# A change to a kernel

A Trainium2 kernel in Tile. Each change is traced through the code before it is run; then its result is given, and at the end why.

## The inputs

From the reference program:

~~~python
D_MODEL = 1024
BATCH = 1
SEQ = 1024
DEPTH = 1
EPS = 1e-6
CHUNK = 128
GM_GROUPS = 8
GM_GROUP_DIM = 64
GM_WIDTH = GM_GROUPS * GM_GROUP_DIM
WINDOW = 128
Q_HEADS = 8
KV_HEADS = 2
Q_PER_KV = Q_HEADS // KV_HEADS
HEAD_DIM = 64
ATTN_WIDTH = Q_HEADS * HEAD_DIM
KV_WIDTH = KV_HEADS * HEAD_DIM
REL_BUCKETS = 32
REL_MAX_EXACT = REL_BUCKETS // 2
REL_MAX_DIST = 128
N_GROUPS_MOE = 4
EXPERTS_PER_GROUP = 4
N_EXPERTS = N_GROUPS_MOE * EXPERTS_PER_GROUP
TOP_K = 2
EXPERT_FF = 512
MASK_VALUE = -1e30
SPLIT_SIZES = (GM_WIDTH, GM_WIDTH, ATTN_WIDTH, KV_WIDTH, KV_WIDTH, D_MODEL, D_MODEL)
SPLIT_POINTS = tuple(int(v) for v in np.cumsum(SPLIT_SIZES)[:-1])
IN_WIDTH = int(sum(SPLIT_SIZES))
kernel_name = "hybrid_gmlp_swa_sink_hiermoe_block"
_drawn_inputs = setup_inputs
def setup_inputs(seed: int = 0) -> dict:
    key = jax.random.key(seed)
    ks = jax.random.split(key, 20)
    f32 = jnp.float32
    nrm = lambda k, shape, scale: jax.random.normal(k, shape, f32) * scale
    L = DEPTH
    return {
        "x": jax.random.normal(ks[0], (BATCH, SEQ, D_MODEL), f32),
        "attn_norm_g": 1.0 + nrm(ks[1], (L, D_MODEL), 0.02),
        "w_in": nrm(ks[2], (L, D_MODEL, IN_WIDTH), D_MODEL ** -0.5),
        "gm_v_norm_g": 1.0 + nrm(ks[3], (L, GM_WIDTH), 0.02),
        "gm_w_spatial": nrm(ks[4], (L, GM_GROUPS, CHUNK, CHUNK), CHUNK ** -0.5),
        "gm_b_spatial": 1.0 + nrm(ks[5], (L, GM_GROUPS, CHUNK), 0.02),
        "attn_sinks": nrm(ks[6], (L, Q_HEADS), 0.5),
        "rel_bias": nrm(ks[7], (REL_BUCKETS, Q_HEADS), 0.5),
        "w_proj_a": nrm(ks[8], (L, GM_WIDTH, D_MODEL), GM_WIDTH ** -0.5),
        "w_proj_b": nrm(ks[9], (L, ATTN_WIDTH, D_MODEL), ATTN_WIDTH ** -0.5),
        "w_out": nrm(ks[10], (L, D_MODEL, D_MODEL), D_MODEL ** -0.5),
        "ffn_norm_g": 1.0 + nrm(ks[11], (L, D_MODEL), 0.02),
        "router_group_w": nrm(ks[12], (L, D_MODEL, N_GROUPS_MOE), D_MODEL ** -0.5),
        "router_group_b": nrm(ks[13], (L, N_GROUPS_MOE), 0.01),
        "router_expert_w": nrm(ks[14], (L, N_GROUPS_MOE, D_MODEL, EXPERTS_PER_GROUP), D_MODEL ** -0.5),
        "router_expert_b": nrm(ks[15], (L, N_GROUPS_MOE, EXPERTS_PER_GROUP), 0.01),
        "expert_w_gate": nrm(ks[16], (L, N_EXPERTS, D_MODEL, EXPERT_FF), D_MODEL ** -0.5),
        "expert_w_up": nrm(ks[17], (L, N_EXPERTS, D_MODEL, EXPERT_FF), D_MODEL ** -0.5),
        "expert_w_down": nrm(ks[18], (L, N_EXPERTS, EXPERT_FF, D_MODEL), EXPERT_FF ** -0.5),
        "final_norm_g": 1.0 + nrm(ks[19], (D_MODEL,), 0.02),
    }
def setup_inputs(seed=0):
    import zlib
    import numpy as np
    out = dict(_drawn_inputs(seed))
    spreads = {}
    factors = {'attn_norm_g': 2.819,
     'gm_v_norm_g': 25.859,
     'gm_b_spatial': 14.624,
     'attn_sinks': 49.842,
     'router_group_b': 42.664,
     'router_expert_b': 64.0,
     'final_norm_g': 8.038,
     'ffn_norm_g': 8.0}
    for name, (base, spread) in spreads.items():
        noise = np.random.default_rng([zlib.crc32(name.encode()), seed]).standard_normal(out[name].shape)
        drawn = base * np.exp(spread * noise) if base else spread * noise
        out[name] = __import__('jax').numpy.asarray(drawn.astype(out[name].dtype))
    for name, factor in factors.items():
        out[name] = (out[name] * factor).astype(out[name].dtype)
    return out
~~~

## The kernel

This version passes the check below. Parts that the changes do not touch are left out, as marked.

~~~python
import math
from contextlib import ExitStack
import concourse.bass as bass
import concourse.tile as tile
from concourse import mybir
from concourse._compat import with_exitstack
from concourse.masks import make_identity
F32 = mybir.dt.float32
F32R = mybir.dt.float32r
BF16 = mybir.dt.bfloat16
I32 = mybir.dt.int32
AF = mybir.ActivationFunctionType
# ... lines 13 to 16 left out
P = 128
H = P // 2
S = 1024
D = 1024
KT = D // P
NT = S // P
HT = 4
HS = HT * P
NH = 8
HD = 64
GM = 512
# ... lines 28 to 31 left out
FK = FF // P
EPS = 1e-6
NEG = -1e30
CAP = S
XW = D + 8
NOWHERE = 1 << 20
C_U, C_V, C_Q, C_K, C_VV, C_GA, C_GB = 0, 512, 1024, 1536, 1664, 1792, 2816
RSQRT_C2 = (2.0 ** (-26 / 27), 2.0 ** (-8 / 9), 2.0 ** (-2 / 3))
# ... lines 40 to 45 stand in the diff
BESIDE = {("k", 1), ("k", 2), ("k", 3), ("f1", 5), ("f1", 7), ("y", 0), ("y", 1)}
POOL_LO = (8, 9, 10, 11)
RAW_FIRST = ("t4",) * 4 + ("raw", "raw", "yt", "hT", "early") + ("t4",) * 4 + ("yt", "early")
RAW_NEXT = ("raw",) * 2 + ("t4",) * 4 + ("rawp",) * 3
LOAD_AFTER = {
    **{g: (g + 9,) for g in range(4)}, 4: (15, 16), 5: (17, 18, 19), 6: (13,), 7: (), 8: (14,),
    **{g: (g + 11,) for g in range(9, 13)}, 13: (), 14: (),
}
# ... lines 54 to 57 left out
def kernel_body(
    ctx: ExitStack,
    tc: tile.TileContext,
    x: bass.AP,
    attn_norm_g: bass.AP,
    w_in: bass.AP,
# ... lines 64 to 66 left out
    attn_sinks: bass.AP,
# ... lines 68 to 72 left out
    router_group_w: bass.AP,
    router_group_b: bass.AP,
# ... lines 75 to 82 left out
    c_misc: bass.AP,
    out: bass.AP,
    dbg=None,
):
# ... lines 87 to 89 left out
    w_in = w_in[0]
# ... lines 91 to 98 left out
    h_d = dram.tile([S, D], F32, name="h_d")
    bias_d = dram.tile([NH, 384], F32, name="bias_d")
    const = ctx.enter_context(tc.tile_pool(name="const", bufs=1))
    small = ctx.enter_context(tc.tile_pool(name="small", bufs=2))
    rawp = ctx.enter_context(tc.tile_pool(name="rawp", bufs=3))
    ringp = ctx.enter_context(tc.tile_pool(name="ringp", bufs=5))
    t4 = ctx.enter_context(tc.tile_pool(name="t4", bufs=6))
    slots = ctx.enter_context(tc.tile_pool(name="slots", bufs=12))
    ps = ctx.enter_context(tc.tile_pool(name="ps", bufs=1, space=PSUM))
    def tmp4(shape, dt, name):
        t = t4.tile([P, XW], F32, tag="t4", name=name)
        n = math.prod(shape[1:])
        v = t[0 : shape[0], 0:n]
        if dt != F32:
            v = v.bitcast(dt)
        if len(shape) > 2:
            names = " ".join("abc"[: len(shape) - 1])
            v = v.rearrange(
                f"p ({names}) -> p {names}", **dict(zip("abc", shape[1:]))
            )
        return v
    t2_pool = []
    def tmp2(name):
        return t2_pool[-1].tile([P, 512], F32, tag="t2", bufs=len(t2_pool) + 1, name=name)
    def slot8(shape, dt, name):
        return slots.tile(shape, dt, tag="s8", name=name)
    def ps_mm(name):
        return ps.tile([P, 512], F32, tag="mm", bufs=4, name=name)
    def ps_tp(name):
        return ps.tile([P, 512], F32, tag="tp", bufs=2, name=name)
    def ps_sc(name):
        return ps.tile([P, 512], F32, tag="sc", bufs=2, name=name)
    ident = const.tile([P, P], F32, name="ident")
    make_identity(nc, ident)
    def split_hi_lo(hi, lo, src, scale=None):
        if scale is None:
            nc.scalar.activation(hi, src, AF.Copy)
            nc.vector.tensor_tensor(lo, src, hi, ALU.subtract)
        else:
            nc.scalar.activation(hi, src, AF.Copy, scale=scale)
            nc.vector.scalar_tensor_tensor(lo, src, scale, hi, ALU.mult, ALU.subtract)
    def granule(name, srcs, lo=nc.vector):
        raw = rawp.tile([P, 1024], F32, tag="raw", name=f"raw_{name}")
        for view, src in srcs:
            nc.sync.dma_start(view(raw), src)
        w = ringp.tile([P, 2, 1024], F32R, tag="w", name=f"w_{name}")
        nc.scalar.activation(w[:, 0, :], raw, AF.Copy)
        lo.tensor_tensor(w[:, 1, :], raw, w[:, 0, :], ALU.subtract)
        return w
    def mm3(acc, lhi, llo, rhi, rlo, start, stop):
# ... lines 149 to 154 stand in the diff
        z = y[:].bitcast(F32)
        for i, c2 in enumerate(RSQRT_C2):
            t = small.tile([P, n], F32, tag=f"rs_t{n}", name=f"{name}_t{i}")
            if n == 1:
                yield nc.vector.scalar_tensor_tensor(t, z, src, z, ALU.mult, ALU.mult)
            else:
                yield nc.vector.tensor_tensor(t, z, z, ALU.mult)
# ... lines 162 to 181 stand in the diff
            first_rows_of.append(
                nc.values_load(
                    base_i[0:1, p : p + 1], engines=[mybir.EngineType.SP],
                    min_val=0, max_val=(NE - 1) * CAP,
                )
            )
        return first_rows_of[p]
    class Granules:
# ... lines 190 to 192 left out
        def srcs(self, g):
            p, k = divmod(g, 12)
            if k < KT:
                rows = bass.ds(first_row(p) + k * P, P)
                return [(lambda r: r[:, 0:FF], wg[rows, :]), (lambda r: r[:, FF : 2 * FF], wu[rows, :])]
            return [(lambda r: r, wd[bass.ds(first_row(p) // 2 + (k - KT) * P, P), :])]
        def load(self, g):
            if g >= 12 * NE:
                return
            at = RAW_FIRST[g] if g < len(RAW_FIRST) else RAW_NEXT[g % 9]
            if at == "rawp":
                raw = rawp.tile([P, 1024], F32, tag="raw", name=f"raw_e{g}")[:]
            elif at == "t4":
                raw = tmp4([P, 1024], F32, f"raw_e{g}")
            elif at == "early":
                raw = early[0][:, 1, :]
            else:
                bufs = 2 if at == "raw" else 1
                raw = moe.tile([P, XW], F32, tag=at, bufs=bufs, name=f"raw_e{g}")[:, 0:1024]
            for view, src in self.srcs(g):
                nc.sync.dma_start(view(raw), src)
            self.raw[g] = raw
        def take(self, g):
# ... lines 216 to 218 left out
            else:
                w = slot8([P, 2, 1024], F32R, f"w_e{g}")
            self.split_tiles.append(w)
        def fill(self, g, pool_lo=(), later=None):
            w, k = self.split_tiles[g], g % 12
            raw, hi, low = self.raw[g], w[:, 0, :], w[:, 1, :]
            if k < KT:
                f = g2T[:, k : k + 1]
                nc.scalar.activation(hi, raw, AF.Copy, scale=f)
                def lo():
                    nc.vector.scalar_tensor_tensor(low, raw, f, hi, ALU.mult, ALU.subtract)
            else:
                nc.scalar.activation(hi, raw, AF.Copy)
                eng = nc.gpsimd if k in pool_lo else nc.vector
                def lo():
                    eng.tensor_tensor(low, raw, hi, ALU.subtract)
            if later is None:
                lo()
            else:
                later.append(lo)
        def split(self, g, *args, **kw):
            while len(self.split_tiles) <= g:
                self.take(len(self.split_tiles))
            self.fill(g, *args, **kw)
            for more in LOAD_AFTER.get(g, (g + 9,)):
                self.load(more)
    granules = Granules()
    early = []
# ... lines 247 to 268 stand in the diff
        nc.vector.tensor_tensor(rw, rw, g2T[:, :, None].to_broadcast([P, KT, 20]), ALU.mult)
        nc.gpsimd.memset(ones_b, 1.0)
        nc.gpsimd.affine_select(
            out=up_b, in_=ones_b, compare_op=ALU.is_gt, fill=0.0, base=0,
            pattern=[[1, P]], channel_multiplier=-1,
        )
        nc.gpsimd.memset(ecum, 0.0)
        nc.gpsimd.iota(ids, pattern=[[P, NT]], base=0, channel_multiplier=1)
# ... lines 277 to 281 left out
        slot = tmp4([P, P], I32, "slot")
        nc.gpsimd.iota(slot, pattern=[[1, P]], base=0, channel_multiplier=0)
        nc.vector.tensor_copy(islot, slot)
    nsinks = const.tile([P, NH], F32, name="nsinks")
    sinks = const.tile([P, NH], F32, name="sinks")
    rbias = const.tile([P, 20], F32, name="rbias")
    bsT = const.tile([P, NG], F32, name="bsT")
    rw = const.tile([P, KT, 20], F32, name="rw")
    misc = const.tile([P, 48], F32, name="misc")
    desc4 = misc[:, 0:4]
    ebase = misc[:, 16:32]
    rank_at = misc[:, 32:48]
    ones_b = const.tile([P, P], BF16, name="ones_b")
    up_b = const.tile([P, P], BF16, name="up_b")
    g2T = const.tile([P, KT], F32, name="g2T")
# ... lines 297 to 308 left out
    with ExitStack() as dctx:
        dense = dctx.enter_context(tc.tile_pool(name="dense", bufs=1))
        t2_pool.append(dense)
        k2 = [dense.tile([P, 5 * P], F32R, name=f"k2{g}") for g in range(2)]
        klo = dense.tile([P, 5 * P], F32R, name="klo")
        vt = dense.tile([P, 5, 2, P], F32R, name="vt")
        bias = dense.tile([P, NH, 2 * P], F32, name="bias")
        def setup_bias():
            rb = small.tile([32, NH], F32, tag="rb", bufs=1, name="rb")
            nc.scalar.dma_start(rb, rel_bias)
            bk = tmp4([32, 384], F32, "bk")
# ... lines 320 to 326 left out
            rs = []
# ... lines 328 to 353 left out
        def setup_ws(hf):
            wsT = slot8([P, 2, NG, P], F32R, f"wsT_{hf}")
            for hh in range(2):
                w = tmp4([P, 4, P], F32, f"ws{hh}_{hf}")
# ... lines 358 to 364 left out
                pt = ps_tp(f"ps_ws{hh}_{hf}")
                for g in range(4):
                    nc.tensor.transpose(pt[:, g * P : (g + 1) * P], w[:, g, :], ident)
                sl = slice(4 * hh, 4 * hh + 4)
                split_hi_lo(
                    wsT[:, 0, sl, :].rearrange("p g t -> p (g t)"),
                    wsT[:, 1, sl, :].rearrange("p g t -> p (g t)"), pt,
                )
            return wsT
        def load_gB(src, name):
            g = tmp4([P, D], F32, name)
            nc.scalar.dma_start(g, src.partition_broadcast(P))
            return g
        def proj_T(acc, w, xh):
            for k in range(KT):
                mm3(
                    acc, w[:, 0, k, :], w[:, 1, k, :], xh[0][k // 4][:, k % 4, :], xh[1][k // 4][:, k % 4, :],
                    k == 0, k == KT - 1,
                )
        def col_granule(name, c0):
            return granule(
                name,
                [(lambda r: r[:].rearrange("p (k c) -> p k c", c=P),
                  w_in[:, c0 : c0 + P].rearrange("(k p) c -> p k c", p=P))],
            )[:].rearrange("p s (k c) -> p s k c", c=P)
        def row_granule(name, src, c0, i, lo=nc.vector):
            g = granule(
                f"{name}{i}",
                [(lambda r: r[:].rearrange("p (k c) -> p k c", c=512),
                  src[2 * i * P : (2 * i + 2) * P, c0 : c0 + 512].rearrange("(k p) c -> p k c", p=P))],
                lo,
            )
            return g[:].rearrange("p s (k c) -> p s k c", c=512)
        def row_granules(name, src, c0):
            return [row_granule(name, src, c0, i) for i in range(4)]
        def proj_rows(acc, lhi, llo, gs):
# ... lines 401 to 491 stand in the diff
                gp = halves[g]
                nc.scalar.activation(k2[g][gp, P : 5 * P], acc[gp], AF.Copy)
                nc.vector.tensor_tensor(
                    klo[gp, P : 5 * P], acc[gp], k2[g][gp, P : 5 * P], ALU.subtract
                )
                nc.scalar.activation(k2[g][halves[1 - g], P : 5 * P], acc[gp], AF.Copy)
            w = col_granule(f"v_{hf}", C_VV)
            acc = ps_mm(f"ps_v_{hf}")
# ... lines 500 to 513 stand in the diff
                     w_in[:, C_Q + (4 * g + c) * HD : C_Q + (4 * g + c + 1) * HD].rearrange(
                         "(k p) d -> p k d", p=P))
                    for g in range(2)
                ]
# ... lines 518 to 523 stand in the diff
                        scale=HD ** -0.5,
                    )
            if hf == 0:
                reverse_bias(rs)
                setup_consts()
            wsT = setup_ws(hf)
            sv = slot8([P, HT, GM], F32, f"sv_{hf}")
            for g2 in range(NG // 2):
                pp = ps_mm(f"ps_sv_{hf}_{g2}")
                for j in range(2):
                    g = 2 * g2 + j
                    dsl = slice(g * HD, (g + 1) * HD)
                    mm3(
                        pp[:, j * 256 : (j + 1) * 256], wsT[:, 0, g, :], wsT[:, 1, g, :],
                        vln[0][:, :, dsl], vln[1][:, :, dsl], True, True,
# ... lines 539 to 546 left out
            gs = row_granules(f"gu_{hf}_", w_in, C_U)
            aT = [slot8([P, 4, HS], F32R, f"aT{i}_{hf}") for i in range(2)]
            for i in range(HT):
                acc = ps_mm(f"ps_gu_{hf}_{i}")
                proj_rows(
                    acc, lambda k: xh[0][k // 4][:, k % 4, tiles[i]],
                    lambda k: xh[1][k // 4][:, k % 4, tiles[i]], gs,
                )
                gu = tmp2(f"gu_{hf}_{i}")
                nc.scalar.activation(gu, acc, AF.Gelu_apprx_tanh)
                nc.vector.tensor_tensor(sv[:, i, :], sv[:, i, :], gu, ALU.mult)
                pt = ps_tp(f"ps_a_{hf}_{i}")
                for k in range(4):
                    nc.tensor.transpose(pt[:, k * P : (k + 1) * P], sv[:, i, k * P : (k + 1) * P], ident)
                sl = (slice(None), slice(None), tiles[i])
                split_hi_lo(aT[0][sl], aT[1][sl], pt[:].rearrange("p (k t) -> p k t", t=P))
            mg = [slot8([P, 4, HS], F32, f"mg{i}_{hf}") for i in range(2)]
            bT = [slot8([P, 4, HS], F32R, f"bT{i}_{hf}") for i in range(2)]
            def attn_probs(i, g):
# ... lines 566 to 570 left out
                gp = halves[g]
                sc = tmp4([P, 4, 2 * P], F32, f"sc_{n}_{g}")
                nm = small.tile([P, 4], F32, tag="nm", name=f"nm_{n}_{g}")
                den = small.tile([P, 4], F32, tag="den", name=f"den_{n}_{g}")
                for j in range(2):
# ... lines 576 to 580 left out
                    for c2 in range(2):
# ... lines 582 to 588 left out
                        nc.scalar.activation(
                            sc[:, c, 0:kw], sc[:, c, 0:kw], AF.Exp, bias=nm[:, c : c + 1], scale=-1.0,
                            accum_out=den[:, c : c + 1],
# ... lines 592 to 603 left out
            def attn_values(i, g, sc):
# ... lines 605 to 608 left out
                for kb in range(nk):
                    pt = ps_tp(f"ps_pt_{n}_{g}_{kb}")
# ... lines 611 to 627 left out
            def gate(br, j, c_gate):
                w = col_granule(f"g{br}{j}_{hf}", c_gate + j * P)
                acc = ps_mm(f"ps_g{br}{j}_{hf}")
# ... lines 631 to 633 left out
            def proj(br, j, wp, srcT):
                acc = ps_mm(f"ps_p{br}{j}_{hf}")
# ... lines 636 to 654 left out
            chains = [(i, g) for i in range(HT) for g in range(2)]
            live = []
            for j in range(KT):
# ... lines 658 to 664 left out
                acc = proj("a", j, wp, aT)
# ... lines 666 to 668 left out
            ms = [slot8([P, 2, KT, P], F32R, f"ms{i}_{hf}") for i in range(HT)]
            ths = [gate("b", 0, C_GB)[0]]
            attn_values(*live.pop(0))
            for j in range(KT):
# ... lines 673 to 677 left out
                acc = proj("b", j, wp, bT)
# ... lines 679 to 692 left out
            ssq = small.tile([P, 2, HT], F32, tag="ssq4", name=f"ssq4_{hf}")
            lg = small.tile([P, 2, HT, 20], F32, tag="lg", bufs=1, name=f"lg_{hf}")
            for nh in range(2):
                gs = row_granules(f"wo{nh}_{hf}_", w_out, nh * 512)
# ... lines 697 to 700 left out
                for i in range(HT):
                    acc = ps_mm(f"ps_o_{hf}_{nh}_{i}")
# ... lines 703 to 707 left out
                    last = hf == 1 and nh == 1
# ... lines 709 to 711 left out
                    if last and i == HT - 1:
                        region.enter_context(
                            tc.manual_schedule(
                                engines={mybir.EngineType.DVE, mybir.EngineType.Activation}
# ... lines 716 to 723 left out
                    else:
                        first = routed[i]
                        steps = route(
# ... lines 727 to 729 left out
                        if last and i == HT - 2:
                            while next(steps) != t0 + first:
                                pass
                            waiting = steps
                        else:
                            both = [waiting, steps] if last and i == HT - 1 else [steps]
# ... lines 736 to 740 left out
        def logits(n, nh, h, ssq):
            junk = tmp2(f"junk_{n}_{nh}")
            nc.scalar.activation(junk, h, AF.Square, accum_out=ssq)
            pt = ps_tp(f"ps_h_{n}_{nh}")
            for k in range(4):
                nc.tensor.transpose(pt[:, k * P : (k + 1) * P], h[:, k * P : (k + 1) * P], ident)
            hT = tmp2(f"hT_{n}_{nh}")
            nc.scalar.activation(hT, pt, AF.Copy)
            pl = ps_sc(f"ps_l_{n}_{nh}")
            for k in range(4):
                nc.tensor.matmul(
                    pl[:, 0:20], hT[:, k * P : (k + 1) * P], rw[:, 4 * nh + k, :],
# ... lines 753 to 755 left out
        def small_tile(shape, tag, n):
            return small.tile([P, *shape], F32, tag=tag, name=f"{tag}_{n}")
        def take_turns(*chains):
            chains = list(chains)
            while chains:
                for c in list(chains):
                    if next(c, chains) is chains:
                        chains.remove(c)
                    else:
                        yield
        def first_max(mx, oh, vals, name):
            full = list(oh.shape)
            tag = "g" if name[0] == "g" else "e"
            wide = (slice(None),) * (len(full) - 1) + (None,)
            t = small.tile(full, F32, tag=f"ft_{tag}", name=f"ft_{name}")
            r = small.tile(full[:-1], F32, tag=f"fr_{tag}", name=f"fr_{name}")
            d = desc4[(slice(None),) + (None,) * (len(full) - 2) + (slice(None),)].to_broadcast(full)
# ... lines 773 to 777 left out
        def place(i, hl, oh):
            if i == 0:
                xlate.extend(ps_mm(f"ps_late_{nh}") for nh in range(2))
            for nh in range(2):
                cs = slice(nh * 512, (nh + 1) * 512)
# ... lines 783 to 786 left out
        def route(n, hs, ssq, lg, pl):
            T = len(hs)
            if n == LATE[0]:
                xearly.append(early[0][:, 0, :])
                nc.gpsimd.dma_start(xearly[0], xs_d[0:P, 0:D])
            for i, h in enumerate(hs):
                nc.scalar.dma_start(h_d[(n + i) * P : (n + i + 1) * P, :], h)
            ms = small_tile([T], "ms2", n)
            yield nc.vector.tensor_tensor(ms, ssq[:, 0, :], ssq[:, 1, :], ALU.add)
            yield nc.vector.tensor_scalar(ms, ms, 1.0 / D, EPS, ALU.mult, ALU.add)
            rstd = small_tile([T], "rstd2", n)
            yield from rsqrt_steps(rstd[:], ms[:], T, f"n2_{n}")
# ... lines 799 to 804 stand in the diff
                rows.append(row)
                if n + i in LATE:
                    hl = slot8([P, 2, D], F32R, f"hl_{n + i}")
                    nc.scalar.activation(hl[:, 0, :], h, AF.Copy, scale=r)
                nc.scalar.activation(row[:, 0:D], h, AF.Copy, scale=r)
                if n + i in LATE:
                    oh = small.tile([P, P], F32R, tag="place", name=f"place_{n}")
                    late.append((hl, oh))
                    for nh in range(2):
                        cs = slice(nh * 512, (nh + 1) * 512)
                        nc.gpsimd.tensor_tensor(hl[:, 1, cs], row[:, cs], hl[:, 0, cs], ALU.subtract)
                nc.gpsimd.tensor_copy(row[:, D + 4 : D + 5].bitcast(I32), ids[:, n + i : n + i + 1])
                nc.gpsimd.memset(row[:, D + 5 : XW], 0.0)
# ... lines 818 to 820 left out
            for i in range(T):
                r = rstd[:, i : i + 1]
                if i < T - 1:
                    nc.vector.tensor_tensor(l[:, i, :], lg[:, 0, i, :], lg[:, 1, i, :], ALU.add)
                    a, b = l[:, i, :], rbias
                else:
                    nc.vector.scalar_tensor_tensor(
                        l[:, i, :], lg[:, 0, i, :], r, rbias, ALU.mult, ALU.add
                    )
                    a, b = pl, l[:, i, :]
                for dst, c in ((elv[:, i, :], slice(4, 20)), (gl[:, i, :], slice(0, 4))):
# ... lines 832 to 835 left out
            yield from take_turns(first_max(v1, oh1, el, f"a{n}"), first_max(gm, goh, gl, f"g{n}"))
            gohw = goh[:].rearrange("p t g -> p (t g)")
            eoh = small_tile([2, T, NE], "eoh", n)
            eb = small.tile([P, T, NE], BF16, tag="eb", name=f"eb_{n}")
            pr = ps_sc(f"ps_r_{n}")
            if n in LATE:
                mine = small_tile([1], "mine", n)
            if n == NT - 1:
                counts.append(ps_sc("ps_cnt")[:, 0:NE])
# ... lines 845 to 852 left out
            def ranks():
                yield nc.vector.scalar_tensor_tensor(el2, oh1, -3e38, el, ALU.mult, ALU.add)
                yield from first_max(v2, oh2, el2, f"b{n}")
# ... lines 856 to 907 left out
            def row_weights():
# ... lines 909 to 916 left out
                for i in range(T):
                    yield nc.vector.tensor_reduce(
                        rows[i][:, D : D + 4], cw[:, 0, i].rearrange("p (g e) -> p e g", e=4),
                        AX.X, ALU.add,
                    )
            yield from take_turns(places(), row_weights())
            for i in range(T):
                for j in range(2):
# ... lines 925 to 929 left out
                    for before in puts:
                        tc.declare_no_dep(
                            put.ins, before.ins, reason="every queue row is written once"
                        )
                    puts.append(put)
        def clear_queues(j):
            if j == 0:
                zero = tmp4([P, XW], F32, "zero")
                nc.gpsimd.memset(zero, 0.0)
                nc.gpsimd.memset(zero[:, D + 4 : D + 5].bitcast(I32), NOWHERE)
                zeros.append(zero)
            for e in (2 * j, 2 * j + 1):
                nc.scalar.dma_start(xs_d[e * CAP : e * CAP + P, :], zeros[0])
        zeros = []
        puts = []
        late = []
        counts = []
        xearly = []
        xlate = []
# ... lines 949 to 955 stand in the diff
        nc.vector.tensor_copy(cnt_i[:, 0:2], pc[:, 0:2])
        for nh in range(2):
            cs = slice(nh * 512, (nh + 1) * 512)
            nc.vector.tensor_tensor(xearly[0][:, cs], xlate[nh], xearly[0][:, cs], ALU.add)
    def order_experts():
        def square_tile(name):
            t = tmp2(name)
            return t[:, 0 : NE * NE].rearrange("p (a b) -> p a b", b=NE)
        def row_tile(shape, tag, n):
            return small.tile([P, *shape], F32, tag=tag, name=f"{tag}_{n}")
# ... lines 966 to 970 left out
        nc.vector.scalar_tensor_tensor(key, cnt, float(NE * CAP), ebase, ALU.mult, ALU.subtract)
# ... lines 972 to 977 left out
        at = square_tile("at")
# ... lines 979 to 990 left out
        place_tables(slice(2, NE), base)
        yield
    def place_tables(ps, base):
        n = ps.stop - ps.start
        cn = cnt[:, ps]
        st = small.tile([P, n], F32, tag="el2", name=f"st_{n}")
        nc.vector.tensor_scalar(st, cn, float(-P), 0.0, ALU.add, ALU.max)
        nc.vector.tensor_tensor(start_i[:, ps], st, base[:, ps], ALU.add)
        dup = small.tile([P, n], F32, tag="oh1", name=f"dup_{n}")
        nc.vector.tensor_scalar(dup, cn, float(P - 1), None, ALU.add)
        up = small.tile([P, n], I32, tag="oh2", name=f"up_{n}")
        nc.vector.tensor_copy(up, dup)
        nc.vector.tensor_scalar(up, up, 7, 7, ALU.logical_shift_right, ALU.logical_shift_left)
        nc.vector.tensor_tensor(dup, up, cn, ALU.subtract)
        for rows, to in ((iota_p, dup_i), (iota_h, dup2_i)):
            far = small.tile([P, n], F32, tag="oh2", name=f"far_{n}")
            nc.vector.tensor_scalar(far, dup, rows, float(NOWHERE), ALU.is_gt, ALU.mult)
            nc.vector.tensor_copy(to[:, ps], far)
    def load_x(src, name, tag="t4", **kw):
# ... lines 1010 to 1017 left out
    def transpose_x(xt, name, first=4, meta_src=None, xT=None):
# ... lines 1019 to 1026 left out
        for q in range(2):
            pt = ps_tp(f"ps_xT_{name}_{q}")
# ... lines 1029 to 1052 left out
        xT, meta, e, dup, name, at=None, keep=False, bank=ps_mm, bank_T=ps_sc, accs=None, done=0
    ):
        at = at or (lambda step: None)
        dn = granules.split_tiles[12 * e + KT : 12 * e + 12]
        hT = moe.tile([P, 2, FK, P], F32R, tag="hT", bufs=1, name=f"hT_{name}")
        accs = accs or [bank(f"ps_gu_{name}_{f}") for f in range(2)]
# ... lines 1059 to 1064 left out
        def hidden_T(f, hid):
            pt = bank_T(f"ps_hT_{name}_{f}")
# ... lines 1067 to 1140 left out
    def half_tile(xt, xT, meta, e, name, fill):
# ... lines 1142 to 1144 left out
        hi, lo = slice(0, H), slice(H, P)
        pt = ps_tp(f"ps_xT_{name}")
# ... lines 1147 to 1162 left out
        accs = [ps_sc(f"ps_gu_{name}_{f}") for f in range(2)]
# ... lines 1164 to 1178 left out
        def hidden_T(f, hid):
            pt = ps_tp(f"ps_hT_{name}_{f}")[:, 0:P]
# ... lines 1181 to 1251 left out
    region.enter_context(
        tc.manual_schedule(
            engines={mybir.EngineType.PE, mybir.EngineType.SP, mybir.EngineType.Pool}
# ... lines 1255 to 1265 left out
    for e in range(NE - 1):
        accs = [ps_mm(f"ps_gu_{e}_{f}") for f in range(2)]
# ... lines 1268 to 1278 left out
        got = {}
# ... lines 1280 to 1297 left out
    fgB, junk = fj[:, 0, :], fj[:, 1, :]
# ... lines 1299 to 1316 left out
    def rstd_steps(rstd, ssq, n, name):
        yield nc.vector.tensor_scalar(ssq, ssq, 1.0 / D, EPS, ALU.mult, ALU.add)
        yield from rsqrt_steps(rstd[:], ssq[:], n, f"n3_{name}")
    def final_rstd(ssq, n, name):
        rstd = small.tile([P, n], F32, tag="rstdf", name=f"rstdf_{name}")
        for _ in rstd_steps(rstd, ssq, n, name):
# ... lines 1323 to 1326 left out
    def add_rows(ys, cw, rows, name):
        ssq = small.tile([P, 2], F32, tag="nm", name=f"ssqf_{name}")
# ... lines 1329 to 1339 left out
        for before in puts:
            tc.declare_no_dep(p.ins, before.ins, reason="an expert has a token once")
        puts.append(p)
    def finish(rows, ssq, idx, name, also=()):
        lo, hi = slice(0, 512), slice(512, D)
# ... lines 1345 to 1348 left out
        rstd = final_rstd(ssq[:, 0:1], 1, name)
# ... lines 1350 to 1356 left out
            h = rawp.tile([P, 1024], F32, tag="raw", name=f"hb_{m}")[:]
# ... lines 1358 to 1363 left out
        nc.scalar.activation(junk, hb[m], AF.Square, accum_out=ssqs[m // 4][:, m % 4 : m % 4 + 1])
    def all_rows(ys, cw, rows, name):
        rstd = []
        def scale(m):
            row, r = (rows, rstd[0][:, 4:5]) if m is None else (hb[m], rstd[m // 4][:, m % 4 : m % 4 + 1])
            if m in (1, 3, 7, None):
                nc.scalar.activation(row, row, AF.Copy, scale=r)
                nc.gpsimd.tensor_tensor(row, row, fgB, ALU.mult)
            else:
                final_scale(row, r, fgB)
            if m is not None:
                nc.sync.dma_start(out[m * P : (m + 1) * P, :], row)
        squares(4)
        ssq = add_rows(ys, cw, rows, name)
# ... lines 1378 to 1388 left out
        rstd.append(small.tile([P, 4], F32, tag="rstdf", name=f"rstdf_{name}1"))
        steps = rstd_steps(rstd[1], ssqs[1], 4, f"{name}1")
        for _ in range(6):
# ... lines 1392 to 1394 left out
        for _ in steps:
# ... lines 1396 to 1437 left out
        for _ in all_rows(ys, cw, rows, f"{e}b"):
# ... lines 1439 to 1441 left out
def _constants():
# ... lines 1443 to 1452 left out
    misc = np.zeros(48, np.float32)
# ... lines 1454 to 1462 left out
_OUTS = [((1, 1024, 1024), 'float32')]
def kernel(**inputs):
# ... lines 1465 to 1472 left out
    for name in _INS + _CONSTS:
        a = _np.ascontiguousarray(inputs[name] if name in inputs else consts[name])
        arrays[f"in_{name}_dram"] = a
        args.append(nc.dram_tensor(f"in_{name}_dram", a.shape, _mybir.dt.from_np(a.dtype), kind="ExternalInput").ap())
    for i, (shape, dtype) in enumerate(_OUTS):
        dt = _mybir.dt.from_np(_np.dtype(dtype))
        args.append(nc.dram_tensor(f"out_{i}_dram", shape, dt, kind="ExternalOutput").ap())
# ... lines 1480 to 1482 left out
    got = tuple(r.results[0][f"out_{i}_dram"] for i in range(len(_OUTS)))
    return got[0]
~~~

## The check

Each version is built for the chip and then run in the instruction-level simulator with its race detector on. The run must end, and the outputs must be finite and agree with the reference within bounds. A version can fail by a data race, a semaphore race, a deadlock, NaN or inf, wrong values, a read of memory that it has not written, or a refusal by the build. The simulator fills memory that was never written with NaN and refuses most reads of bytes that still belong to an earlier tile. Tile gives a tile its slot at its first write; tiles of one tag take their slots in the order in which the code first writes them, while other ready work may be reordered; a deadlock over slots is found when the kernel is built.

## Change 1, to the kernel above

~~~diff
--- before.py
+++ after.py
@@ -40,6 +40,8 @@
 LATE = (6, 7)
 SPLIT_AT = ((0,), (1,), (2,), (3,)), ((4, 5), (6,), (8,), ())
 FIRST = 3
+WARM = 32
+WARM_ROUTE = 16
 AHEAD = {("k", 1): (3, 4), ("k", 2): (5,), ("f1", 5): (6, 7), ("f1", 7): (8,), ("y", 0): (9, 10), ("y", 1): (11,)}
 AHEAD_0 = {("f1", 7): (3, 4), ("y", 0): (5, 6, 7), ("y", 1): (8, 9, 10, 11)}
 ORDER_AT = {("f1", 5), ("y", 2)}
@@ -149,6 +151,10 @@
         nc.tensor.matmul(acc, lhi, rhi, start=start, stop=False)
         nc.tensor.matmul(acc, lhi, rlo, start=False, stop=False)
         nc.tensor.matmul(acc, llo, rhi, start=False, stop=stop)
+    def keep_warm(bank, n):
+        warm = bank("ps_warm")
+        for _ in range(n):
+            nc.tensor.transpose(warm[:, 0:P], ident, ident)
     def rsqrt_steps(dst, src, n, name):
         y = small.tile([P, n], I32, tag=f"rs_y{n}", name=f"{name}_y")
         yield nc.vector.tensor_scalar(y, src.bitcast(I32), -0.5, RSQRT_SEED, ALU.mult, ALU.add)
@@ -162,20 +168,12 @@
                 yield nc.vector.tensor_tensor(t, t, src, ALU.mult)
             nxt = dst
             if i < 2:
-                nxt = small.tile([P, n], F32, tag=f"rs_n{n}", name=f"{name}_n{i}")[:]
+                nxt = small.tile([P, n], F32, tag=f"rs_n{n}_{name[0:2]}", name=f"{name}_n{i}")[:]
             yield nc.vector.scalar_tensor_tensor(nxt, t, -3.0 * c2, z, ALU.add, ALU.mult)
             z = nxt
     def rsqrt(*args):
         for _ in rsqrt_steps(*args):
             pass
-    def rms_rstd(src, junk, name):
-        ssq = small.tile([P, 1], F32, tag="ssq", name=f"{name}_ssq")
-        nc.scalar.activation(junk, src, AF.Square, accum_out=ssq)
-        ms = small.tile([P, 1], F32, tag="ms", name=f"{name}_ms")
-        nc.vector.tensor_scalar(ms, ssq, 1.0 / D, EPS, ALU.mult, ALU.add)
-        rstd = small.tile([P, 1], F32, tag="rstd", name=f"{name}_rstd")
-        rsqrt(rstd[:], ms[:], 1, name)
-        return rstd
     first_rows_of = [0, CAP]
     def first_row(p):
         if p == len(first_rows_of):
@@ -247,22 +245,22 @@
     lows = []
     region = ExitStack()
     def load_consts():
-        nc.scalar.dma_start(sinks, attn_sinks[0].partition_broadcast(P))
-        nc.scalar.dma_start(misc, c_misc.partition_broadcast(P))
-        nc.scalar.dma_start(
+        nc.sync.dma_start(sinks, attn_sinks[0].partition_broadcast(P))
+        nc.sync.dma_start(misc, c_misc.partition_broadcast(P))
+        nc.sync.dma_start(
             bsT, gm_b_spatial[0].rearrange("g t -> t g"), allow_slow_non_contiguous=True
         )
-        nc.scalar.dma_start(rbias[:, 0:4], router_group_b[0].partition_broadcast(P))
-        nc.scalar.dma_start(
+        nc.sync.dma_start(rbias[:, 0:4], router_group_b[0].partition_broadcast(P))
+        nc.sync.dma_start(
             rbias[:, 4:20], router_expert_b[0].rearrange("g e -> (g e)").partition_broadcast(P)
         )
-        nc.scalar.dma_start(rw[:, :, 0:4], router_group_w[0].rearrange("(k p) g -> p k g", p=P))
+        nc.sync.dma_start(rw[:, :, 0:4], router_group_w[0].rearrange("(k p) g -> p k g", p=P))
         for g in range(NGRP):
-            nc.scalar.dma_start(
+            nc.sync.dma_start(
                 rw[:, :, 4 + 4 * g : 8 + 4 * g],
                 router_expert_w[0, g].rearrange("(k p) e -> p k e", p=P),
             )
-        nc.scalar.dma_start(
+        nc.sync.dma_start(
             g2T, ffn_norm_g[0].rearrange("(k p) -> p k", p=P), allow_slow_non_contiguous=True
         )
     def setup_consts():
@@ -401,91 +399,154 @@
             for k in range(KT):
                 g = gs[k // 2]
                 mm3(acc, lhi(k), llo(k), g[:, 0, k % 2, :], g[:, 1, k % 2, :], k == 0, k == KT - 1)
-        def normed_input(hf, got):
+        def normed_rows(hf):
             n0 = hf * HT
-            xts = {}
-            def load(i):
-                xts[i] = tmp4([P, D], F32, f"x_{n0 + i}")
-                nc.sync.dma_start(xts[i], x[(n0 + i) * P : (n0 + i + 1) * P, :])
-            load(0)
-            gB1 = load_gB(attn_norm_g[0], f"gB1_{hf}")
+            xts, xns, rstds = {}, {}, {}
             xh = [
                 [slot8([P, 4, HS], F32R, f"xh{i}{q}_{hf}") for q in range(2)] for i in range(2)
             ]
-            got["xh"] = xh
-            for i in range(HT):
+            def load(i):
+                xts[i] = tmp4([P, D], F32, f"x_{n0 + i}")
+                return nc.sync.dma_start(xts[i], x[(n0 + i) * P : (n0 + i + 1) * P, :])
+            def rstd_steps(i):
                 n = n0 + i
-                xn = tmp4([P, D], F32, f"xn_{n}")
-                rstd = rms_rstd(xts[i], xn, f"n1_{n}")
-                nc.vector.scalar_tensor_tensor(xn, xts[i], rstd, gB1, ALU.mult, ALU.mult)
-                if i + 1 < HT:
-                    load(i + 1)
-                yield
+                xns[i] = tmp4([P, D], F32, f"xn_{n}")
+                ssq = small.tile([P, 1], F32, tag="ssq", name=f"n1_{n}_ssq")
+                nc.scalar.activation(xns[i], xts[i], AF.Square, accum_out=ssq)
+                ms = small.tile([P, 1], F32, tag="ms", name=f"n1_{n}_ms")
+                yield nc.vector.tensor_scalar(ms, ssq, 1.0 / D, EPS, ALU.mult, ALU.add)
+                rstds[i] = small.tile([P, 1], F32, tag="rstd", name=f"n1_{n}_rstd")
+                yield from rsqrt_steps(rstds[i][:], ms[:], 1, f"n1_{n}")
+            def scale(i, gB1):
+                nc.vector.scalar_tensor_tensor(xns[i], xts[i], rstds[i], gB1, ALU.mult, ALU.mult)
+            def transposed(i):
                 for q in range(2):
-                    pt = ps_tp(f"ps_x_{n}_{q}")
+                    pt = ps_tp(f"ps_x_{n0 + i}_{q}")
                     for k in range(4):
                         nc.tensor.transpose(
-                            pt[:, k * P : (k + 1) * P], xn[:, (4 * q + k) * P : (4 * q + k + 1) * P], ident
+                            pt[:, k * P : (k + 1) * P], xns[i][:, (4 * q + k) * P : (4 * q + k + 1) * P], ident
                         )
                     sl = (slice(None), slice(None), slice(i * P, (i + 1) * P))
                     split_hi_lo(
                         xh[0][q][sl], xh[1][q][sl], pt[:].rearrange("p (k t) -> p k t", t=P)
                     )
-                yield
-            gmg = got["gmg"] = tmp4([P, GM], F32, f"gmg_{hf}")
+            return xh, load, rstd_steps, scale, transposed
+        def load_gmg(hf):
+            gmg = tmp4([P, GM], F32, f"gmg_{hf}")
             nc.scalar.dma_start(gmg, gm_v_norm_g[0].partition_broadcast(P))
+            return gmg
+        def gmlp_v(hf, xh, gmg):
+            vln = [slot8([P, HT, GM], F32R, f"vln{i}_{hf}") for i in range(2)]
+            accs, acts = {}, []
+            def products(i, gs, j):
+                t = slice(i * P, (i + 1) * P)
+                if j == 0:
+                    accs[i] = ps_mm(f"ps_gv_{hf}_{i}")
+                for a, b in ((0, 0), (1, 0), (0, 1)):
+                    for k in (2 * j, 2 * j + 1):
+                        nc.tensor.matmul(
+                            accs[i], xh[a][k // 4][:, k % 4, t], gs[j][:, b, k % 2, :],
+                            start=k + a + b == 0, stop=k == KT - 1 and b == 1,
+                        )
+            def normed(i):
+                gv = tmp2(f"gv_{hf}_{i}")
+                acts.append(nc.scalar.activation(gv, accs[i], AF.Gelu_apprx_tanh))
+                st = small.tile([P, 6], F32, tag="bst", name=f"bst_{hf}_{i}")
+                yield nc.vector.bn_stats(st, gv)
+                mv = small.tile([P, 2], F32, tag="mv", name=f"mv_{hf}_{i}")
+                yield nc.vector.bn_aggr(mv, st)
+                ve = small.tile([P, 1], F32, tag="ve", name=f"ve_{hf}_{i}")
+                yield nc.vector.tensor_scalar(ve, mv[:, 1:2], EPS, None, ALU.add)
+                rs = small.tile([P, 1], F32, tag="lnrs", name=f"lnrs_{hf}_{i}")
+                yield from rsqrt_steps(rs[:], ve[:], 1, f"ln_{hf}_{i}")
+                nc.vector.scalar_tensor_tensor(gv, gv, mv[:, 0:1], gmg, ALU.subtract, ALU.mult)
+                split_hi_lo(vln[0][:, i, :], vln[1][:, i, :], gv, scale=rs[:, 0:1])
+            return vln, products, normed, acts
+        def run(*chains):
+            for _ in take_turns(*chains):
+                pass
         def first_input():
-            got, gs = {}, []
             with tc.manual_schedule(
-                engines={mybir.EngineType.SP, mybir.EngineType.Activation, mybir.EngineType.DVE}
+                engines={
+                    mybir.EngineType.SP, mybir.EngineType.Activation, mybir.EngineType.DVE,
+                    mybir.EngineType.PE, mybir.EngineType.Pool,
+                }
             ):
-                steps = normed_input(0, got)
-                for lo in ((), (nc.vector,), (nc.gpsimd, nc.vector, nc.gpsimd)):
-                    for eng in lo:
-                        gs.append(row_granule("gv_0_", w_in, C_V, len(gs), eng))
-                    next(steps)
-                for _ in steps:
-                    pass
-            return got["xh"], got["gmg"], gs
+                keep_warm(ps_sc, WARM)
+                xh, load, rstd_steps, scale, transposed = normed_rows(0)
+                load(0)
+                gB1 = load_gB(attn_norm_g[0], "gB1_0")
+                gs = []
+                def split_v(j, lo):
+                    gs.append(row_granule("gv_0_", w_in, C_V, j, lo))
+                run(rstd_steps(0))
+                scale(0, gB1)
+                split_v(0, nc.vector)
+                load(1)
+                run(rstd_steps(1))
+                transposed(0)
+                split_v(1, nc.gpsimd)
+                gmg = load_gmg(0)
+                vln, products, normed, acts = gmlp_v(0, xh, gmg)
+                products(0, gs, 0)
+                scale(1, gB1)
+                split_v(2, nc.vector)
+                products(0, gs, 1)
+                split_v(3, nc.vector)
+                load(2)
+                transposed(1)
+                products(0, gs, 2)
+                products(0, gs, 3)
+                run(rstd_steps(2))
+                scale(2, gB1)
+                after = load(3)
+                run(normed(0))
+                for i in range(1, HT):
+                    for j in range(3):
+                        products(i, gs, j)
+                    if i < HT - 1:
+                        transposed(i + 1)
+                    products(i, gs, 3)
+                    if i == 1:
+                        run(rstd_steps(3))
+                        scale(3, gB1)
+                    else:
+                        run(normed(i - 1))
+                run(normed(HT - 1))
+            with tc.issue_after(after.ins):
+                load_consts()
+            return xh, vln, acts[2]
         def second_input():
-            got = {}
-            for _ in normed_input(1, got):
-                pass
-            return got["xh"], got["gmg"], None
-        def half(hf, xh, gmg, gs):
+            xh, load, rstd_steps, scale, transposed = normed_rows(1)
+            load(0)
+            gB1 = load_gB(attn_norm_g[0], "gB1_1")
+            for i in range(HT):
+                run(rstd_steps(i))
+                scale(i, gB1)
+                if i + 1 < HT:
+                    load(i + 1)
+                transposed(i)
+            return xh, load_gmg(1)
+        def second_v(xh, gmg):
+            gs = row_granules("gv_1_", w_in, C_V)
+            vln, products, normed, acts = gmlp_v(1, xh, gmg)
+            for i in range(HT):
+                for j in range(4):
+                    products(i, gs, j)
+                run(normed(i))
+            return xh, vln, None
+        def half(hf, xh, vln, act):
             t0 = hf * HT
             halves = [slice(0, HD), slice(HD, P)]
             tiles = [slice(i * P, (i + 1) * P) for i in range(HT)]
-            gs = gs or row_granules(f"gv_{hf}_", w_in, C_V)
-            vln = [slot8([P, HT, GM], F32R, f"vln{i}_{hf}") for i in range(2)]
-            for i in range(HT):
-                acc = ps_mm(f"ps_gv_{hf}_{i}")
-                proj_rows(
-                    acc, lambda k: xh[0][k // 4][:, k % 4, tiles[i]],
-                    lambda k: xh[1][k // 4][:, k % 4, tiles[i]], gs,
-                )
-                gv = tmp2(f"gv_{hf}_{i}")
-                act = nc.scalar.activation(gv, acc, AF.Gelu_apprx_tanh)
-                if hf == 0 and i == 0:
-                    with tc.issue_after(act.ins):
-                        load_consts()
-                st = small.tile([P, 6], F32, tag="bst", name=f"bst_{hf}_{i}")
-                nc.vector.bn_stats(st, gv)
-                mv = small.tile([P, 2], F32, tag="mv", name=f"mv_{hf}_{i}")
-                nc.vector.bn_aggr(mv, st)
-                ve = small.tile([P, 1], F32, tag="ve", name=f"ve_{hf}_{i}")
-                nc.vector.tensor_scalar(ve, mv[:, 1:2], EPS, None, ALU.add)
-                rs = small.tile([P, 1], F32, tag="lnrs", name=f"lnrs_{hf}_{i}")
-                rsqrt(rs[:], ve[:], 1, f"ln_{hf}_{i}")
-                nc.vector.scalar_tensor_tensor(gv, gv, mv[:, 0:1], gmg, ALU.subtract, ALU.mult)
-                split_hi_lo(vln[0][:, i, :], vln[1][:, i, :], gv, scale=rs[:, 0:1])
             rs = setup_bias() if hf == 0 else None
             qS = [slot8([P, 4, HS], F32R, f"qS{g}_{hf}") for g in range(2)]
             if hf > 0:
                 for t in (*k2, klo):
                     nc.scalar.activation(t[:, 0:P], t[:, 4 * P : 5 * P], AF.Copy)
                 nc.scalar.activation(vt[:, 0], vt[:, 4], AF.Copy)
-            w = col_granule(f"k_{hf}", C_K)
+            with tc.issue_after(act.ins) if act else ExitStack():
+                w = col_granule(f"k_{hf}", C_K)
             acc = ps_mm(f"ps_k_{hf}")
             proj_T(acc, w, xh)
             for g in range(2):
@@ -500,14 +561,15 @@
             proj_T(acc, w, xh)
             vT = tmp2(f"vT_{hf}")
             nc.scalar.activation(vT, acc, AF.Copy)
-            pt = ps_tp(f"ps_vt_{hf}")
-            for i in range(HT):
-                nc.tensor.transpose(pt[:, i * P : (i + 1) * P], vT[:, i * P : (i + 1) * P], ident)
-            for g in range(2):
-                split_hi_lo(
-                    vt[:, 1:5, g, halves[g]], vt[:, 1:5, g, halves[1 - g]],
-                    pt[:].rearrange("p (t d) -> p t d", d=P)[:, :, halves[g]],
-                )
+            def values():
+                pt = ps_tp(f"ps_vt_{hf}")
+                for i in range(HT):
+                    nc.tensor.transpose(pt[:, i * P : (i + 1) * P], vT[:, i * P : (i + 1) * P], ident)
+                for g in range(2):
+                    split_hi_lo(
+                        vt[:, 1:5, g, halves[g]], vt[:, 1:5, g, halves[1 - g]],
+                        pt[:].rearrange("p (t d) -> p t d", d=P)[:, :, halves[g]],
+                    )
             for c in range(4):
                 raw_cols = [
                     (lambda r, g=g: r[:].rearrange("p (k g d) -> p k g d", g=2, d=HD)[:, :, g, :],
@@ -518,6 +580,8 @@
                 w = granule(f"q{c}_{hf}", raw_cols)[:].rearrange("p s (k c) -> p s k c", c=P)
                 acc = ps_mm(f"ps_q{c}_{hf}")
                 proj_T(acc, w, xh)
+                if c == 0:
+                    values()
                 for g in range(2):
                     split_hi_lo(
                         qS[g][halves[g], c, :], qS[g][halves[1 - g], c, :], acc[halves[g]],
@@ -799,6 +863,7 @@
             if n == LATE[-1]:
                 for i, parts in enumerate(late):
                     place(i, *parts)
+                keep_warm(ps_mm, WARM_ROUTE)
             rows = []
             for i, h in enumerate(hs):
                 row, r = tmp4([P, XW], F32, f"row_{n + i}"), rstd[:, i : i + 1]
@@ -949,7 +1014,7 @@
         one = small.tile([P, 1], F32, tag="one", bufs=1, name="one")
         nc.gpsimd.memset(one, 1.0)
         nc.scalar.activation(one, one, AF.Square)
-        half(1, *half(0, *first_input()))
+        half(1, *second_v(*half(0, *first_input())))
         pc = counts[0]
         cnt = small_tile([NE], "sp", "cnt")
         nc.vector.tensor_copy(cnt, pc)
~~~

### Trace

1. The diff, hunk by hunk.
 - Constants `WARM = 32`, `WARM_ROUTE = 16`.
 - `keep_warm(bank, n)`: one PSUM tile, n transposes of `ident` into columns 0:128.
 - `rsqrt_steps`: tag `rs_n{n}` becomes `rs_n{n}_{name[0:2]}`; `rms_rstd` goes.
 - `load_consts`: DMAs move from the scalar to the sync queue.
 - `normed_input` is split into `normed_rows` and `load_gmg`; `gmlp_v` takes over the V products and norm from `half`; `run` is new; `first_input` is hand ordered on five engines; `second_input` returns two values; `second_v` is new; `half` takes `xh, vln, act`. Tags t4, s8, raw, w, t2, mm, tp, sc and small ones are touched.
 - The V transposes (tag tp) move into `values()`, called after q0's products.
 - `route` for tile 7 calls `keep_warm(ps_mm, 16)`.
 - The driver line is `half(1, *second_v(*half(0, *first_input())))`.

2. `keep_warm` at the start. Who writes `ident`? `make_identity(nc, ident)` is traced earlier, so the read has a tracked producer. Operands are F32 SBUF, output F32 PSUM, 128 columns in one bank, legal for TensorE. The 32 writes share bytes on one engine, and the Trainium skill's PSUM page says TensorE writes land in issue order. Nobody reads `warm`, so no unwritten byte is consumed. The tile frees after transpose 32. Its name repeats in the later call, as `far_{n}` repeats within the loop of `place_tables`; the tags differ anyway.

3. Names. Does `run` see `take_turns`, defined below it? Both belong to `kernel_body`, and the first call is at the driver line, after `def take_turns`. With one chain, `next` runs to exhaustion, so statements after the last yield (the `split_hi_lo` into `vln`) do execute. The inner `rstd_steps` and `load` are local to `normed_rows`, so the later function of the same name does not replace them.

4. The new accumulation. `products(i, gs, j)` runs (a,b) = (0,0), (1,0), (0,1), with k = 2j, 2j+1. For j=0, `start=k + a + b == 0` holds only for k=0, a=b=0, the first matmul. Is any later start in the bank possible? For j=1 the smallest sum is 2, so no. `stop` holds at k=7, b=1: the last matmul of j=3. Terms are hi·hi, lo·hi, hi·lo for all eight k, exactly `mm3`'s set in another order. Shapes: 128 stationary columns, `gs[j][:, b, k % 2, :]` is 512 wide, one bank. Values agree up to fp32 order.

5. t4, six slots. First writes: x_0, gB1, xn_0, x_1, xn_1, gmg fill all six. x_2 is the seventh: x_0's last reader is `scale(0, gB1)`, issued earlier. xn_2 (eighth) can use x_1, read last by `scale(1, gB1)`, or xn_0, read last by `transposed(0)`. x_3 is ninth, xn_3 tenth; by then xn_1 has passed `transposed(1)` and x_2 has passed `scale(2, gB1)`. Every release is traced before the write that needs it.

6. Other slots. raw has three: `split_v(3)` loads the fourth, waiting for raw0's Act and DVE readers in `split_v(0, nc.vector)`. SP runs x_0, raw0, x_1, raw1, raw2, raw3, x_2, x_3, and none of these needs a later SP item. The four `w` tiles leave one of five for k; v waits for the last `products(3, gs, 0)`. mm: four accumulators, four banks. t2: gv_2 waits for gv_0, finished in `normed(0)`. s8: four xh plus two vln is 6 of 12.

7. Can the five in-order queues wait in a circle? Act: Square0, hi0, Square1, transposed(0) hi, hi1, hi2, hi3, transposed(1) hi, Square2, gelu0. PE: warm, transposed(0), products(0,0), products(0,1), transposed(1), products(0,2), products(0,3). gelu0 needs products(0,3), which needs hi3/lo3 and `transposed(1)` only for later tiles; all precede gelu0. products(0,1) needs Pool's lo1, Pool's only split. Every dependence points back in trace order, and step 6 adds no forward one, so no circle appears.

8. Last trips. i=1: products j 0..2, transposed(2), products j=3, `rstd_steps(3)`, scale(3). i=2: transposed(3), then normed(1). i=3: normed(2). After the loop: normed(3). With normed(0) before it, all four tiles of `vln` are written. `transposed(3)` follows scale(3), so xn_3 is scaled, not the Square junk. `rstd` has two buffers; rstds[2] reuses rstds[0], already read by scale(0).

9. `load_consts`. `issue_after(after.ins)` hangs the SP DMAs behind x_3's load, which is traced first. Are the tiles read before being written? `setup_consts` and the rest of `half` are traced after `first_input`, so each read gets a tracked dependency. DMA completion is not queue order, but that dependency is on completion.

10. `acts[2]` is the gelu of tile 2, traced earlier; the k split on Act goes behind it. For hf=1 `act` is None and `ExitStack()` stands in. `values()` reads `vT` and `halves`, neither rebound before c=0 in the printed lines; `vt` is written there and attention comes later. tp rotates through two banks as before, with Act and DVE readers releasing each.

11. Second half. `second_input` keeps the former order: load, gB1, per tile Square, scale, next load, transposes, then gmg. The call to it and `half`'s return are left out; a plain hand-on of the returned tuple fits `second_v(xh, gmg)`. `second_v` returns three values, matching `half(1, xh, vln, act)`. In this half the rsqrt chains stay whole.

12. `keep_warm(ps_mm, 16)` in `route`. Does a fifth mm bank starve? `xlate` holds two of four banks until the `xearly` additions; warm takes a third, needing only an older `ps_o` bank to be drained. The two accumulators of expert 0 are first written after the `xearly` additions, which free `xlate`'s banks, and warm's frees without any reader. Could its transposes clear bits of the open `xlate` sums? Clearing covers only the bank written, and live tiles occupy separate banks.

13. Space. Only `rs_n` tags multiply: a few tags times two buffers of tens of bytes, some hundreds of bytes. Known large pools: t4 24768, raw 12288, w 40960, s8 98304, dense about 25088, sum 201408 of about 212992 per partition. `const` and `small` are partly hidden, so the total cannot be formed; this stays the least certain place, though growth is small.

14. Weighing. No race, unwritten read or wrong term was found. The riskiest new access is tile reuse under five fixed queues, closed by x_2's slot being freed at `scale(0, gB1)`, and the extra mm bank, closed by a tile without a reader. Remaining doubt lies in hidden lines and the SBUF margin. The forecast is a pass.

Verdict before the run: it passes the check (chance of passing: 82 in 100).

### Result

The version passed the check.

## Why change 1 passed

A near version deadlocked:

~~~text
DeadlockException: Deadlock detected!
Tile raw_q2_0_700 (needed by I-701, InstDMACopy from kernel.py::144) is waiting for a slot of tag 'raw' of pool 'rawp' (bufs=3); all of that tag's slots are held by raw_q0_0_630, raw_q1_0_665, raw_v_0_589.
Tile w_v_0_591 (needed by I-592, InstActivation from kernel.py::146) is waiting for a slot of tag 'w' of pool 'ringp' (bufs=5); all of that tag's slots are held by w_gv_0_0_181, w_gv_0_1_202, w_gv_0_2_237, w_gv_0_3_257, w_k_0_555.
Tile n1_2_n1_322 (needed by I-323, InstTensorScalarPtr from kernel.py::167) is waiting for a slot of tag 'rs_n1' of pool 'small' (bufs=2); all of that tag's slots are held by ln_0_0_n0_320, n1_2_n0_314.
[cut]
~~~

From that version to this one (the hunks that bear on the fault; 12 others are left out):

~~~diff
--- before.py
+++ after.py
@@ -164,5 +169,5 @@
             nxt = dst
             if i < 2:
-                nxt = small.tile([P, n], F32, tag=f"rs_n{n}", name=f"{name}_n{i}")[:]
+                nxt = small.tile([P, n], F32, tag=f"rs_n{n}_{name[0:2]}", name=f"{name}_n{i}")[:]
             yield nc.vector.scalar_tensor_tensor(nxt, t, -3.0 * c2, z, ALU.add, ALU.mult)
             z = nxt
@@ -481,32 +483,38 @@
                 scale(0, gB1)
                 split_v(0, nc.vector)
+                load(1)
+                run(rstd_steps(1))
                 transposed(0)
-                load(1)
                 split_v(1, nc.gpsimd)
                 gmg = load_gmg(0)
-                vln, products, normed = gmlp_v(0, xh, gmg)
-                steps = rstd_steps(1)
+                vln, products, normed, acts = gmlp_v(0, xh, gmg)
                 products(0, gs, 0)
-                run(steps)
+                scale(1, gB1)
                 split_v(2, nc.vector)
+                products(0, gs, 1)
+                split_v(3, nc.vector)
                 load(2)
-                products(0, gs, 1)
-                scale(1, gB1)
+                transposed(1)
                 products(0, gs, 2)
-                split_v(3, nc.vector)
-                transposed(1)
                 products(0, gs, 3)
-                load(3)
+                run(rstd_steps(2))
+                scale(2, gB1)
+                after = load(3)
+                run(normed(0))
                 for i in range(1, HT):
-                    last = i == HT - 1
-                    run(normed(i - 1), *(() if last else (rstd_steps(i + 1),)))
-                    if not last:
-                        scale(i + 1, gB1)
-                    for j in range(4):
-                        if j == 3 and not last:
-                            transposed(i + 1)
+                    for j in range(3):
                         products(i, gs, j)
+                    if i < HT - 1:
+                        transposed(i + 1)
+                    products(i, gs, 3)
+                    if i == 1:
+                        run(rstd_steps(3))
+                        scale(3, gB1)
+                    else:
+                        run(normed(i - 1))
                 run(normed(HT - 1))
-            return xh, vln
+            with tc.issue_after(after.ins):
+                load_consts()
+            return xh, vln, acts[2]
         def second_input():
             xh, load, rstd_steps, scale, transposed = normed_rows(1)
~~~

The easiest place to break was the two-slot `rs_n{n}` tag. In `rsqrt_steps` the write of `n1` reads `z`, which is `n0`, so one chain holds two slots at that instruction. Slots are held until the last reader, by Tile's allocation as the message shows it.

The near version interleaved two chains: `run(normed(i - 1), *(() if last else (rstd_steps(i + 1),)))`. With `i` = 1 they are `ln_0_0` and `n1_2`. The message says `n1_2_n1_322` waits on `rs_n1` (bufs=2), held by `ln_0_0_n0_320` and `n1_2_n0_314`. I-323 must itself read `n1_2_n0`, and the readers of `ln_0_0_n0` come later in the fixed DVE order, so neither slot frees. The waits on `raw` and `w` likely follow from the stalled DVE work.

Here two things prevent it. The tag `rs_n{n}_{name[0:2]}` gives `ln` and `n1` chains two slots each. Every `run` printed in `first_input` now also takes a single chain, so a chain finishes before the next begins. Either alone would seem to suffice; neither was run alone.

On a chip. No chip run of this version is shown, and a pass in the simulator leaves that open.

The trace in hindsight. The forecast was right. Steps 4 to 8 carried it: term order, slot turnover and queue order. The recount agrees on the t4 order, the SP order and the sum of 201408 bytes. Step 13 counted the new `rs_n` tags only as space, and step 11 noted whole rsqrt chains for the second half alone. That two slots must be live when `n1` is written was never worked out. Steps 11 and 12 leaned on left-out lines for the call of `second_input` and the bank use around `route`. The pass settles the space doubt in step 13 for this build.

To carry over. When generators that take tiles of one tag are interleaved under a fixed engine order, add up the slots each chain holds at its widest instruction and compare the sum with `bufs`; a tag per chain or running the chains one after another keeps the count separate.
